# A change to a kernel

A Trainium2 kernel in raw Bass. Each change is traced through the code before it is run; then its result is given, and at the end why.

## The inputs

From the reference program:

~~~python
D_MODEL = 1024
BATCH = 1
SEQ = 256
DEPTH = 2
N_META = 16
BLOCK = 128
N_A_LAYERS = DEPTH // 2
N_B_LAYERS = DEPTH - N_A_LAYERS
CONV_WIDTH = 31
N_HEADS = 8
HEAD_DIM = D_MODEL // (2 * N_HEADS)
V_DIM = 2 * HEAD_DIM
ROT_DIM = HEAD_DIM // 4
ROPE_THETA = 500000.0
PEER_HEADS = 8
PEER_KEYS = 128
PEER_EXPERTS = PEER_KEYS * PEER_KEYS
PEER_HALF = 128
PEER_QDIM = 2 * PEER_HALF
PEER_TOPK = 16
PEER_CHUNK = 128
EPS = 1e-6
N_MIXERS = 3
HEAD_DIM_2 = 64
N_HEADS_2 = D_MODEL // HEAD_DIM_2
D_FF = 4 * D_MODEL
ROPE_THETA_2 = 10000.0
NORM_EPS = 1e-6
NEG_INF = -1e30
NSA_KV_GROUPS = 4
NSA_CMP_LEN = 32
NSA_CMP_STRIDE = 16
NSA_CMP_HIDDEN = 4 * HEAD_DIM_2
NSA_SEL_LEN = 64
NSA_TOP_N = 16
NSA_WINDOW = 512
NSA_SEL_QBLOCK = 32
NSA_FORCE_BONUS = 1000.0
FOX_QBLOCK = 128
SWA_KV_HEADS = 2
SWA_WINDOW = 128
BAND_QBLOCK = 128
N_LAYERS_A = len(range(0, DEPTH, N_MIXERS))
N_LAYERS_B = len(range(1, DEPTH, N_MIXERS))
N_LAYERS_C = len(range(2, DEPTH, N_MIXERS))
def setup_inputs(seed=0):
    out = dict(first_inputs(seed))
    for name, value in second_inputs(seed + 1).items():
        if name != "x":
            out[name + "_2"] = value
    return out
def setup_inputs(seed=0):
    import zlib
    import numpy as np
    out = dict(_drawn_inputs(seed))
    spreads = {}
    factors = {'a_norm_g': 8.0,
     'a_pw1_b': 3.706,
     'a_ln_g': 5.103,
     'a_ln_b': 3.687,
     'kv_norm_g': 6.938,
     'b_norm_g': 8.0,
     'b_lambda_k2': 3.258,
     'b_subln_g': 7.771,
     'f_norm_g': 8.0,
     'f_wq': 3.143,
     'f_subkey1': 3.248,
     'f_subkey2': 3.227,
     'f_u': 3.524,
     'f_v': 3.118,
     'final_norm_g': 5.728}
    for name, (base, spread) in spreads.items():
        noise = np.random.default_rng([zlib.crc32(name.encode()), seed]).standard_normal(out[name].shape)
        drawn = base * np.exp(spread * noise) if base else spread * noise
        out[name] = jnp.asarray(drawn.astype(out[name].dtype))
    for name, factor in factors.items():
        out[name] = (out[name] * factor).astype(out[name].dtype)
    return out
~~~

## The kernel

This version passes the check below. Parts that the changes do not touch are left out, as marked.

~~~python
from contextlib import ExitStack
import numpy as np
import concourse.bass as bass
from concourse import mybir
F32 = mybir.dt.float32
F32R = mybir.dt.float32r
U32 = mybir.dt.uint32
I32 = mybir.dt.int32
ALU = mybir.AluOpType
ACT = mybir.ActivationFunctionType
AX_X = mybir.AxisListType.X
P = 128
D = 1024
NC = D // P
META = 16
SEQ = 256
T0 = META + SEQ
MOVED = SEQ - META
NT = SEQ // P
# ... lines 20 to 25 left out
NEG = -1e30
# ... lines 27 to 32 left out
NCMP = (SEQ - CMP_L) // CMP_STEP + 1
GROUPS = 4
SCALE = 0.125
# ... lines 36 to 41 left out
GATHERED = [dict(first=0, dot=5, gelu=24, add=27, every=1), dict(first=META + MOVED, dot=53, gelu=72, add=75, every=1),
            dict(first=META + MOVED, dot=5, gelu=40, add=44, every=2)]
# ... lines 44 to 47 left out
VEC = {}
_at = 0
for _name, _n in VEC_LIST:
    VEC[_name] = _at
    _at += NC * _n
# ... lines 53 to 59 stand in the diff
WARM_LOAD, WARM_SQUARES, WARM_ROOT, WARM_SCALE = 40, 9, 6, 14
WARM_DIFF, WARM_FILL = 20, 6
EXPS_BEFORE = {8: 0, 16: 1}
SECOND_FINISH, SECOND_EVERY, SECOND_TURN = 10, 3, 54
STAGES = [
# ... lines 65 to 110 left out
    for at, (kind, q) in enumerate(STAGES):
# ... lines 112 to 142 left out
def build_program(nc, dram, spill, meta_dram, out):
    stages = lay_out_stages()
    with ExitStack() as ctx:
# ... lines 146 to 149 left out
        def placed(name, shape, at, dt=F32):
# ... lines 151 to 179 left out
        arena_from = (nc.sbuf_base + 31) // 32 * 32
        arena = sb("arena", [P, ARENA])
        banks = ctx.enter_context(nc.psum_tensor("banks", [P, 8, 512], F32))
        cols = {}
        at = 0
# ... lines 185 to 187 left out
        ident, mean_w, iota = cols["ident"], cols["mean_w"], cols["iota"]
# ... lines 189 to 224 left out
        pv.at = max(pv.at, pq.at)
# ... lines 226 to 233 left out
        pv.at = P * KEYS
# ... lines 235 to 253 left out
        av.at = 2 * NC * SEQ + 2 * NC * T0
# ... lines 255 to 258 left out
        av.at = 4 * NC * SEQ + 32 * P + 2 * SEQ + P
# ... lines 260 to 276 left out
        at = cb_at
# ... lines 278 to 284 left out
        at = cc_at
# ... lines 286 to 288 left out
        pair_mask, cmp_mask, cmp_rows = set_c["pair_mask"], set_c["cmp_mask"], set_c["cmp_rows"]
# ... lines 290 to 295 left out
        cc.at = (cc.at + 7) // 8 * 8
        decay_at = cc.at
        kcT, vcT = cc(2, SEQ), cc(2, SEQ)
        fz = Carve(cc.at)(6, SEQ)
        fz_end = cc.at + 6 * SEQ
        gates = cc(NT, 48)
# ... lines 302 to 305 left out
        cc.at = max(cc.at, fz_end)
        rope_out = Carve(cc.at)(3, SEQ)
        pair_p = cc(4, 2 * SEQ)
        cc.at = (cc.at + 7) // 8 * 8
        blocks_at = cc.at
        blocks = [cc(16, GROUPS * NCMP) for _ in range(2)]
        cc.at = max(cc.at, blocks_at + 2 * 2 * 2 * SEQ)
# ... lines 313 to 316 left out
        def rounded(name, at, *dims):
            return nc.alloc_sbuf_tensor_at(name, [P, *dims], F32R, offset=arena_from + 4 * at)
        q_hi, q_lo = rounded("q_hi", 0, NC, SEQ), rounded("q_lo", NC * SEQ, NC, SEQ)
        k_hi, k_lo = rounded("k_hi", 2 * NC * SEQ, NC, SEQ), rounded("k_lo", 3 * NC * SEQ, NC, SEQ)
        dk_hi, dk_lo = rounded("dk_hi", 2 * NC * SEQ, NC, T0), rounded("dk_lo", 2 * NC * SEQ + NC * T0, NC, T0)
        tri_r = rounded("tri_r", tri_at, 3 * P)
# ... lines 323 to 329 stand in the diff
        vc_hi, vc_lo = rounded("vc_hi", cmp_at + 128, 2, 4, P), rounded("vc_lo", cmp_at + 128 + NC * P, 2, 4, P)
        blocks_hi = [rounded(f"blocks_hi{kv}", cmp_at + 128 + kv * 16 * GROUPS * NCMP, 16, GROUPS * NCMP) for kv in range(2)]
# ... lines 332 to 338 stand in the diff
        lam_sum, lam_exp, neg_lam = small[:, 2:4], small[:, 4:6], small[:, 6:7]
        row_max = small[:, 8:14].rearrange("p (a m) -> p a m", a=3)
        neg_max = small[:, 16:22].rearrange("p (a m) -> p a m", a=3)
        row_sum = small[:, 24:30].rearrange("p (a m) -> p a m", a=3)
        sub_ss, sub_root, sub_rstd = (small[:, 44 + 16 * i:60 + 16 * i] for i in range(3))
# ... lines 344 to 398 left out
        rope_hi, qk_hi, zeros_set, masks_rounded = sem("rope_hi"), sem("qk_hi"), sem("zeros_set"), sem("masks_rounded")
        v_hi_ready, decay_hi, decay_split = sem("v_hi_ready"), sem("decay_hi"), sem("decay_split")
        pair_scored, pair_max, pair_exp, pair_coef = (sem(n) for n in ("pair_scored", "pair_max", "pair_exp", "pair_coef"))
        pair_scaled, pair_scaled_pool, pair_turned = (sem(n) for n in ("pair_scaled", "pair_scaled_pool", "pair_turned"))
# ... lines 403 to 456 left out
        class Steps:
            def __init__(self, eng, sem_):
                self.eng, self.sem, self.n = eng, sem_, 0
            def mark(self, ins):
                ins.then_inc(self.sem, 1)
                self.n += 1
                return self.n
            def join(self, n=None):
                self.eng.wait_ge(self.sem, self.n if n is None else n)
            def link(self, ins):
                self.mark(ins)
                self.join()
# ... lines 469 to 486 left out
        def conv_tap(eng, steps, c, w):
# ... lines 488 to 495 left out
            elif w == 1:
                steps.mark(eng.tensor_scalar(o, src, tap, None, ALU.mult))
            else:
                steps.mark(eng.scalar_tensor_tensor(out=o, in0=src, scalar=tap, in1=o, op0=ALU.mult, op1=ALU.add))
            if w == CONV_W - 1:
                steps.join()
                eng.tensor_tensor(sums[0], sums[0], sums[1], ALU.add).then_inc(conv_kept, 1)
# ... lines 503 to 515 left out
        head_sel_ones = scan_ones.broadcast_to([16, SEQ])
# ... lines 517 to 520 left out
        def diff_rope_parts(g):
            return (dk_hi[:, g], dk_lo[:, g]) if g < NC else (q_hi[:, g - NC], q_lo[:, g - NC])
        NSA_SPLIT = [m for m in range(14) if m not in (8, 9)]
        def nsa_rope_parts(m):
            return (q_hi[:, m], q_lo[:, m]) if m < 8 else (k_hi[:, m - 10], k_lo[:, m - 10])
# ... lines 526 to 531 stand in the diff
                for pr in range(8):
                    for b in range(2):
                        units.append(dict(chunk=pr, b=b, k=pr, first=b == 0, last=b == 1, head=2 * pr + b,
                                          v=[(fox_v_hi[:, kt, pr, b], fox_v_lo[:, kt, pr, b]) for kt in range(2)]))
            else:
                for j in range(8):
                    pair = j // 4
                    for i in range(2):
                        for b in range(2):
                            units.append(dict(chunk=j, b=b, k=2 * i + pair, first=b + i == 0, last=b + i == 2,
                                              gate=3 * (4 * (2 * pair + b) + j % 4) + 1 + i,
                                              v=[(nsa_v_hi[:, kt, i, pair, b], nsa_v_lo[:, kt, i, pair, b]) for kt in range(2)]))
            return units
        def block_rows(eng, kv):
            src = (kcT, vcT)[kv]
            dst = blocks[kv].rearrange("p l (g c) -> p l g c", g=GROUPS)
            for g in range(GROUPS):
                rows = slice(64 * (g % 2), 64 * (g % 2) + 64)
                tokens = src[rows, g // 2].rearrange("p (c l f) -> p l f c", l=8, f=2)
                for par in range(2):
                    for half in range(2):
                        ins = eng.tensor_tensor(
                            dst[64 * par:64 * par + 64, 8 * half:8 * half + 8, g],
                            tokens[:, :, par, half:half + NCMP],
                            cmp_pos[rows, kv, par, 8 * half:8 * half + 8].unsqueeze(2).broadcast_to([64, 8, NCMP]), ALU.add)
# ... lines 557 to 563 left out
        def _(sp):
# ... lines 565 to 574 left out
            def dense_stream(s, first, second):
                n0, early = s["n0"], s["early"]
                f0, fused = n0 + early, s["n"] - early
                def chunk(n, i=None):
# ... lines 579 to 586 left out
                def load_in_loop(n, i):
                    sp.wait_ge(lo_ready, plus(2 * (n - CHUNK_SLOTS + 1), i, 16))
                    sp.dma_start(ring[:, slot_of(n), :], chunk(n, i)).then_inc(chunk_landed[slot_of(n)], 16)
# ... lines 590 to 659 left out
        def _(pe):
# ... lines 661 to 1013 left out
            def compress_out():
# ... lines 1015 to 1018 left out
                for pair in range(2):
                    for m in range(2):
                        mm = pe.matmul(banks[:, 5, pair * 64:(pair + 1) * 64], hid_wide[:, m, pair], cmp_w2[:, 1, m],
                                       start=m == 0, stop=m == 1, skip_group_check=True)
                mm.then_inc(cmp_out_summed, 1)
            def attend_pairs(s, units):
                p0, o0, fox = s["p0"], s["o0"], s["kind"] == "fox_attn"
                def cmp_scores():
                    pe.wait_ge(cmp_keys_split, 1)
                    for t in range(NT):
                        for j in range(8):
                            o = banks[:, 5, t * SEQ + j * 32:t * SEQ + (j + 1) * 32]
                            ts = slice(t * P, (t + 1) * P)
                            for n, (q, k) in enumerate(((q_hi, kc_hi), (q_lo, kc_hi), (q_hi, kc_lo))):
                                mm = pe.matmul(o, q[:, j, ts], k[:, j // 4], start=n == 0, stop=n == 2, skip_group_check=True)
                    mm.then_inc(cmp_scored, 1)
                def cmp_turn():
                    pe.wait_ge(cmp_weighed, 1)
                    for pair in range(2):
                        for t in range(NT):
                            at = t * SEQ + pair * P
                            mm = pe.transpose(banks[:, 5, pair * SEQ + t * P:pair * SEQ + (t + 1) * P], cmp_p[:, at:at + P], ident)
                    mm.then_inc(cmp_turned, 1)
                def scores(u):
                    both = units[u:u + 2]
                    if u >= 4:
# ... lines 1045 to 1061 stand in the diff
                def turn(u):
                    pe.wait_ge(pair_scaled, p0 + u + 1)
                    pe.wait_ge(pair_scaled_pool, p0 + u + 1)
                    if u >= 2:
                        pe.wait_ge(pair_lo, p0 + u - 1)
                    for n, at in enumerate((SEQ + P, 0, SEQ)):
                        mm = pe.transpose(banks[:, 2 + u % 2, n * P:(n + 1) * P], pair_p[:, u % 4, at:at + P], ident)
                    mm.then_inc(pair_turned, 1)
                def weigh(u):
                    un = units[u]
                    pe.wait_ge(pair_lo, p0 + u + 1)
                    if un["first"] and un["chunk"] >= 2:
                        pe.wait_ge(out_lo, o0 + un["chunk"] - 1)
                    o = banks[:, 4 + un["chunk"] % 2, 0:SEQ]
                    first = un["first"]
                    if not fox and un["last"]:
                        if u == 3:
                            pe.wait_ge(cmp_pT_ready, 1)
                        pair, r = un["chunk"] // 4, un["chunk"] % 4
                        for v, p in ((vc_hi, cmp_pT_hi), (vc_hi, cmp_pT_lo), (vc_lo, cmp_pT_hi)):
                            pe.matmul(o, v[:, pair, r], p[:, pair], start=False, stop=False, skip_group_check=True)
                    for kt, (vh, vl) in enumerate(un["v"]):
                        at = SEQ if kt == 0 else 0
                        ph, pl = (pair_pT[:, u % 2, i, at:at + SEQ] for i in range(2))
                        for n, (v, p) in enumerate(((vh, ph), (vh, pl), (vl, ph))):
                            mm = pe.matmul(o, v, p, start=first, stop=un["last"] and kt == 1 and n == 2, skip_group_check=True)
# ... lines 1088 to 1092 left out
                for u in range(len(units) + 4):
# ... lines 1094 to 1097 left out
                    if u == 0:
# ... lines 1099 to 1101 left out
                        pe.wait_ge(zeros_set, 3 if fox else 2)
# ... lines 1103 to 1110 left out
            def attend_diff(s):
                n_units = NT * HEADS
                def scores(u):
# ... lines 1114 to 1118 left out
                    for n, (q, k) in enumerate(((q_hi, dk_hi), (q_lo, dk_hi), (q_hi, dk_lo))):
                        for c in range(2):
                            o, rows = banks[:, 2 * (u % 2) + c, 0:T0], slice(64 * c, 64 * c + 64)
# ... lines 1122 to 1199 left out
        def _(act):
# ... lines 1201 to 1349 left out
                    act.wait_ge(tile_scores, stages[s["at"] + 1]["pt0"] + 1)
                    act.activation(dst, src, ACT.Copy, scale=rstd_col[:, 0:1]).then_inc(scores_stored, 1)
            def peer_select(s):
# ... lines 1353 to 1374 left out
                def exps(i):
                    act.wait_ge(tops_ready, s["pt0"] + i + 1)
                    ex = tile_tk[i]["ex"]
                    act.activation(ex, ex, ACT.Exp).then_inc(exps_ready, 1)
# ... lines 1379 to 1382 left out
                def copy_gathered_picks():
                    rows = slice(MOVED - P, MOVED - P + META)
                    for name, src in (("expert", pk["pickedi"].rearrange("p (h j) -> p h j", h=HEADS)), ("weight", pk["gate"])):
                        act.dma_start(meta_dram[name].rearrange("h t j -> t h j"), src[rows]).then_inc(gathered_picks_stored, 16)
# ... lines 1387 to 1516 left out
            def diff_lambda():
                act.wait_ge(lam_steps, 1)
                act.activation(lam_exp, lam_sum, ACT.Exp).then_inc(lam_steps, 1)
            def nsa_proj(s):
# ... lines 1521 to 1532 left out
                act.activation(ident_r[:, :], ident, ACT.Copy).then_inc(masks_rounded, 1)
# ... lines 1534 to 1540 left out
                act.wait_ge(zeros_set, 1)
# ... lines 1542 to 1547 left out
                act.activation(gates[:, :, :], banks[:, 4:6, 0:48], ACT.Sigmoid).then_inc(gates_ready, 1)
            def nsa_compress(s):
# ... lines 1550 to 1572 left out
                for b in range(2):
                    rows = slice(64 * b, 64 * b + 64)
                    src = banks[rows, 4, 0:n].rearrange("p (a b n) -> p a b n", a=2, b=2)[:, :, b]
                    ins = act.activation(kc_hi[rows, :, 16 * b:16 * b + NCMP], src, ACT.Copy)
# ... lines 1577 to 1581 left out
            def attend_pairs(s, units):
                p0, o0, fox = s["p0"], s["o0"], s["kind"] == "fox_attn"
                def cmp_exps():
                    act.wait_ge(cmp_shifted, 1)
                    act.activation(cmp_p, cmp_p, ACT.Exp, scale=SCALE).then_inc(cmp_exp, 1)
                def cmp_round():
                    act.wait_ge(cmp_turned, 1)
                    act.activation(cmp_pT_hi[:, :, :].rearrange("p a t -> p (a t)"), banks[:, 5, :], ACT.Copy)\
                        .then_inc(cmp_pT_hi_ready, 1)
                def exps(u):
                    act.wait_ge(pair_max, p0 + u + 1)
# ... lines 1593 to 1599 stand in the diff
                def round_turned(u):
                    act.wait_ge(pair_turned, p0 + u + 1)
                    if u >= 2:
                        act.wait_ge(pair_weighed, p0 + u - 1)
                    act.activation(pair_pT[:, u % 2, 0, P:2 * SEQ], banks[:, 2 + u % 2, 0:3 * P], ACT.Copy).then_inc(pair_hi, 1)
                def round_out(u):
                    c = units[u]["chunk"]
                    act.wait_ge(pair_weighed, p0 + u + 1)
                    act.activation(x_hi[:, c, META:T0], banks[:, 4 + c % 2, 0:SEQ], ACT.Copy).then_inc(out_hi, 1)
                for u in range(len(units) + 5):
                    if u == 4 and not fox:
                        cmp_round()
                    if 3 <= u < len(units) + 3:
                        round_turned(u - 3)
                    if u < len(units):
# ... lines 1615 to 1617 left out
                    if u >= 5 and units[u - 5]["last"]:
                        round_out(u - 5)
            def attend_diff(s):
# ... lines 1621 to 1630 left out
                def store(u):
                    full = len(diff_unit(u)[3]) * P
# ... lines 1633 to 1635 left out
                    act.activation(probsT[:, u % 2, 0:full], banks[:, 4 + u % 2, 0:full], ACT.Copy).then_inc(turned_stored, 1)
# ... lines 1637 to 1657 left out
            def fox_proj(s):
# ... lines 1659 to 1663 left out
                act.wait_ge(forget_parts, 1)
                steps.link(act.activation(fz[0:16, 1], fz[0:16, 0], ACT.Abs))
                steps.link(act.activation(fz[0:16, 1], fz[0:16, 1], ACT.Exp, scale=-1.0))
                act.activation(fz[0:16, 2], fz[0:16, 1], ACT.Ln, bias=1.0).then_inc(forget_abs, 1)
                for m in range(16, 24):
# ... lines 1669 to 1676 stand in the diff
                    for half in range(2):
                        src = banks[:, 2 * i + half, :].rearrange("p (r b d) -> p r b d", r=4, b=2)
                        for b in range(2):
                            ins = act.activation(fox_v_hi[:, i, 4 * half:4 * half + 4, b, 64 * b:64 * b + 64], src[:, :, b], ACT.Copy)
# ... lines 1681 to 1683 left out
            for s in stages:
# ... lines 1685 to 1695 left out
                elif kind == "q_proj":
                    one = diff_round(s, NC)
                    act.activation(tri_r[:, :], set_b["tri_wide"], ACT.Copy)
                    act.activation(ident_r[:, :], ident, ACT.Copy).then_inc(masks_rounded, 1)
# ... lines 1700 to 1713 left out
        def _(dve):
# ... lines 1715 to 1772 left out
            def norm_add(s):
                tk_ = tok_slice(SEQ)
                by = invert_roots(s["su0"], SEQ)
                for c in range(0, NC, 2):
# ... lines 1777 to 1780 left out
                    dve.tensor_tensor(h[:, c, tk_], h[:, c, tk_], mo[:, c], ALU.add).then_inc(h_final, 1)
            def conv_in(s):
                dve.wait_ge(taps_landed, 16)
                for p_ in range(8):
# ... lines 1785 to 1789 left out
                    dve.scalar_tensor_tensor(out=glu_u[:, p_, CONV_W - 1:], in0=banks[:, (2 * p_) % 4, 0:T0],
                                             scalar=vec("a_pw1_b", 0, p_), in1=glu_sig[:, p_ % 2],
                                             op0=ALU.add, op1=ALU.mult).then_inc(glu_done, 1)
                for c, w in dve_taps_beside(15):
                    conv_tap(dve, steps, c, w)
            def layernorm(s):
                dve.wait_ge(mean_summed, 1)
                steps.link(dve.tensor_copy(mean[:, :], banks[:, 6, 0:T0]))
                for c in range(NC):
                    dve.tensor_tensor(conv_y[:, c], conv_y[:, c], mean[:, :], ALU.subtract).then_inc(centred, 1)
# ... lines 1800 to 1802 left out
            def proj_add(s):
                tk_ = tok_slice(s["tokens"])
                for m in range(8):
# ... lines 1806 to 1808 left out
                    if s["bias"]:
                        ins = dve.scalar_tensor_tensor(out=dst, in0=src, scalar=vec("a_pw2_b", 0, m), in1=dst,
                                                       op0=ALU.add, op1=ALU.add)
                    else:
                        ins = dve.tensor_tensor(dst, src, dst, ALU.add)
# ... lines 1814 to 1830 left out
            def query_top16(j):
                tk, part = tile_tk[0], slice(4 * j, 4 * j + 4)
# ... lines 1833 to 1844 left out
            def peer_select(s):
                tiles, by_pool = peer_token_tiles(s["tokens"]), pool_groups(s)
                def tops(i):
# ... lines 1848 to 1874 left out
                    dve.tensor_tensor(tk["hit"], iota_cand.unsqueeze(1).broadcast_to([P, picks, NCAND]),
                                      flat.unsqueeze(2).broadcast_to([P, picks, NCAND]), ALU.is_equal).then_inc(compared, 1)
# ... lines 1877 to 1922 left out
                        dve.tensor_tensor(pk["gate"], tk["ex"], pk["inv"][:, 0:HEADS].unsqueeze(2).broadcast_to([P, HEADS, TOPK]),
                                          ALU.mult).then_inc(tile_picks, 1)
# ... lines 1925 to 1948 left out
            def dense(s):
# ... lines 1950 to 1958 left out
                def gathered_add(o, j):
# ... lines 1960 to 1966 left out
                    else:
                        dve.wait_ge(meta_row_used, meta_used(o, g))
                        ins = dve.scalar_tensor_tensor(out=meta_x[:, :], in0=meta_row[:, g % 2], scalar=coef[:, j:j + 1],
# ... lines 1970 to 1980 left out
                def gate(b, step):
# ... lines 1982 to 1984 left out
                def gated_rest(b):
                    dve.tensor_tensor(gated_lo[:, b, 0:tokens], act_gated[:, 0:tokens], gated_hi[:, b, 0:tokens].bitcast(F32),
                                      ALU.subtract).then_inc(gated_ready, 1)
# ... lines 1988 to 2061 left out
                if s["what"] == "peer":
                    for b in range(4):
# ... lines 2064 to 2066 left out
                        dve.tensor_tensor(dst, dst, src, ALU.add).then_inc(h_final, 2)
            def rope(s, m_count, tokens, dst, sin, beside=None, followed=0):
                for m in range(m_count):
# ... lines 2070 to 2076 left out
                    dve.tensor_tensor(dst(m), dst(m), rot[:, m % 2, 0:tokens], ALU.add).then_inc(rope_done, 1)
# ... lines 2078 to 2083 left out
                steps.link(dve.tensor_tensor(set_b["rope_sin"], set_b["rope_sin"], rstd[:, :], ALU.mult))
# ... lines 2085 to 2095 left out
            def q_proj(s):
                for j in range(2):
                    steps.link(dve.tensor_tensor(lam_tmp[:, j], lam_vecs[:, 2 * j], lam_vecs[:, 2 * j + 1], ALU.mult))
                dve.reduce_sum(lam_sum, lam_tmp, AX_X).then_inc(lam_steps, 1)
# ... lines 2100 to 2104 left out
            def nsa_proj(s):
# ... lines 2106 to 2119 left out
                for i in range(NT):
                    dve.wait_ge(v_hi_ready, i + 1)
                    src = banks[:, 2 + i, :].rearrange("p (k a b d) -> p k a b d", k=2, a=2, b=2)
                    for b in range(2):
                        cols = slice(64 * b, 64 * b + 64)
                        ins = dve.tensor_tensor(nsa_v_lo[:, i, :, :, b, cols], src[:, :, :, b],
                                                nsa_v_hi[:, i, :, :, b, cols].bitcast(F32), ALU.subtract)
                    ins.then_inc(nsa_v_split, 1)
            def nsa_compress(s):
# ... lines 2129 to 2135 left out
                for pair in range(2):
                    src = banks[:, 5, pair * 64:(pair + 1) * 64].unsqueeze(1).broadcast_to([P, 8, 64])
                    dve.tensor_tensor(work[:, pair * 512:(pair + 1) * 512].rearrange("p (a d) -> p a d", a=8), src,
                                      cmp_rows.unsqueeze(2).broadcast_to([P, 8, 64]), ALU.mult).then_inc(cmp_wide_ready, 1)
                dve.wait_ge(cmp_hi_ready, 1)
                for b in range(2):
                    rows, cols = slice(64 * b, 64 * b + 64), slice(16 * b, 16 * b + NCMP)
                    src = banks[rows, 4, 0:GROUPS * NCMP].rearrange("p (a b n) -> p a b n", a=2, b=2)[:, :, b]
                    ins = dve.tensor_tensor(kc_lo[rows, :, cols], src, kc_hi[rows, :, cols].bitcast(F32), ALU.subtract)
                ins.then_inc(cmp_keys_split, 1)
                for pair in range(2):
                    dve.wait_ge(cmp_hi_ready, pair + 2)
                    dve.tensor_tensor(vc_lo[:, pair].rearrange("p r c -> p (r c)"), work[:, pair * 512:(pair + 1) * 512],
                                      vc_hi[:, pair].rearrange("p r c -> p (r c)").bitcast(F32), ALU.subtract)
            def attend_pairs(s, units):
                p0, o0, fox = s["p0"], s["o0"], s["kind"] == "fox_attn"
                maps = [P, 32, 16]
                by_map = cmp_p.rearrange("p (m n) -> p m n", n=16)
                def cmp_shift():
                    dve.wait_ge(cmp_scored, 1)
                    for t in range(NT):
                        half = slice(t * SEQ, (t + 1) * SEQ)
                        mask = cmp_mask[:, t * 16:(t + 1) * 16].unsqueeze(1).broadcast_to([P, 16, 16])
                        steps.link(dve.tensor_tensor(cmp_p[:, half].rearrange("p (m n) -> p m n", n=16),
                                                     banks[:, 5, half].rearrange("p (m n) -> p m n", n=16), mask, ALU.add))
                    steps.link(dve.reduce_max(cmp_max, by_map, AX_X))
                    dve.tensor_tensor(by_map, by_map, cmp_max.unsqueeze(2).broadcast_to(maps), ALU.subtract)\
                       .then_inc(cmp_shifted, 1)
                def cmp_weigh():
                    dve.wait_ge(cmp_exp, 1)
                    steps.link(dve.reduce_sum(cmp_sum, by_map, AX_X))
                    steps.link(dve.reciprocal(cmp_coef, cmp_sum))
                    for t in range(NT):
                        at = cmp_coef[:, 16 * t:16 * t + 16].rearrange("p (a r b) -> p a r b", a=2, r=4)
                        gate = gates[:, t, :].rearrange("p (a b r f) -> p a r b f", a=2, b=2, r=4)[:, :, :, :, 0]
                        steps.link(dve.tensor_tensor(at, at, gate, ALU.mult))
                    dve.tensor_tensor(by_map, by_map, cmp_coef.unsqueeze(2).broadcast_to(maps), ALU.mult).then_inc(cmp_weighed, 1)
                def cmp_rest():
                    dve.wait_ge(cmp_pT_hi_ready, 1)
                    dve.tensor_tensor(cmp_pT_lo[:, :, :].rearrange("p a t -> p (a t)"), banks[:, 5, :],
# ... lines 2176 to 2196 stand in the diff
                                      pair_pT[:, u % 2, 0, P:2 * SEQ].bitcast(F32), ALU.subtract).then_inc(pair_lo, 1)
                def out_rest(u):
                    c = units[u]["chunk"]
                    dve.wait_ge(out_hi, o0 + c + 1)
# ... lines 2201 to 2210 stand in the diff
                        cmp_weigh()
                    if u == 4 and not fox:
                        cmp_rest()
                    if 3 <= u < len(units) + 3:
                        turned_rest(u - 3)
                    if u >= 5 and units[u - 5]["last"]:
                        out_rest(u - 5)
            def attend_diff(s):
                n_units = NT * HEADS
                def maxima(u):
                    nk = diff_unit(u)[2]
                    dve.wait_ge(scores_ready, u + 1)
                    steps.link(dve.reduce_max(row_max[:, u % 3], banks[:, 2 * (u % 2):2 * (u % 2) + 2, 0:nk], AX_X))
                    dve.tensor_scalar(neg_max[:, u % 3], row_max[:, u % 3], -SCALE, None, ALU.mult).then_inc(max_ready, 1)
                def mix(u):
                    nk = diff_unit(u)[2]
                    dve.wait_ge(exp_done, u + 1)
                    steps.link(dve.reciprocal(recips[:, u], row_sum[:, u % 3]))
# ... lines 2229 to 2231 left out
                    dve.scalar_tensor_tensor(out=first, in0=second, scalar=ratios[:, u:u + 1], in1=first,
                                             op0=ALU.mult, op1=ALU.add).then_inc(maps_mixed, 1)
# ... lines 2234 to 2246 left out
                steps.link(dve.reciprocal(sub_rstd, sub_root))
                dve.wait_ge(o_kept, n_units)
                for half in range(2):
                    for t in range(NT):
                        o = o_tok[:, t, half * 512:(half + 1) * 512].rearrange("p (h e) -> p h e", e=P)
                        at = t * HEADS + 4 * half
                        dve.tensor_tensor(o, o, sub_rstd[:, at:at + 4].unsqueeze(2).broadcast_to([P, 4, P]), ALU.mult)\
                           .then_inc(sub_scaled, 1)
                for b in range(4):
                    dve.wait_ge(out_hi, 2 * b + 2)
                    dve.scalar_tensor_tensor(out=x_lo[:, 2 * b:2 * b + 2, META:T0],
                                             in0=banks[:, b, :].rearrange("p (c t) -> p c t", c=2), scalar=subln_gain,
                                             in1=x_hi[:, 2 * b:2 * b + 2, META:T0].bitcast(F32),
                                             op0=ALU.mult, op1=ALU.subtract).then_inc(out_lo, 2)
            def fox_proj(s):
                for m in range(16):
# ... lines 2263 to 2265 left out
                    dve.tensor_tensor(lo, banks[:, m % 4, 0:SEQ], hi.bitcast(F32), ALU.subtract).then_inc(bank_free, 1)
                dve.wait_ge(forget_summed, 1)
                steps.link(dve.tensor_scalar(fz[0:16, 0], banks[0:16, 4, 0:SEQ], forget_b[0:16, 0:1], None, ALU.add))
                dve.tensor_scalar(fz[0:16, 3], fz[0:16, 0], 0.0, None, ALU.min).then_inc(forget_parts, 1)
                dve.wait_ge(forget_abs, 1)
                steps.link(dve.tensor_tensor(fz[0:16, 3], fz[0:16, 3], fz[0:16, 2], ALU.subtract))
                steps.link(dve.tensor_tensor_scan(fz[0:16, 2], head_sel_ones, fz[0:16, 3], 0.0, ALU.mult, ALU.add))
                dve.tensor_scalar(fz[0:16, 4], fz[0:16, 2], -1.0 / SCALE, None, ALU.mult).then_inc(decay_split, 1)
# ... lines 2274 to 2282 stand in the diff
                        src = banks[:, 2 * i + half, :].rearrange("p (r b d) -> p r b d", r=4, b=2)
                        for b in range(2):
                            at = (slice(None), i, slice(4 * half, 4 * half + 4), b, slice(64 * b, 64 * b + 64))
                            dve.tensor_tensor(fox_v_lo[at], src[:, :, b], fox_v_hi[at].bitcast(F32), ALU.subtract)
# ... lines 2287 to 2322 left out
        def _(pool):
# ... lines 2324 to 2358 left out
            def presum(s):
                tk_ = tok_slice(s.get("tokens", SEQ))
                for c in range(1, NC - 2):
                    pool.wait_ge(squares_ready, s["sq0"] + c + 1)
                    ins = pool.tensor_tensor(squares[:, 0, tk_], squares[:, 0, tk_], squares[:, c, tk_], ALU.add)
# ... lines 2364 to 2366 left out
            def norm_add(s):
                for j in range(NC // 2):
                    c = 2 * j + 1
                    pool.wait_ge(mo_scaled, s["hp0"] + j + 1)
                    pool.tensor_tensor(h[:, c, META:T0], h[:, c, META:T0], mo[:, c], ALU.add).then_inc(h_final_pool, 1)
            def sum_taps(list_):
                for c, w in list_:
# ... lines 2374 to 2380 left out
                    if w == CONV_W - 1:
                        steps.join()
                        pool.tensor_tensor(sums[0], sums[0], sums[1], ALU.add).then_inc(conv_kept, 1)
# ... lines 2384 to 2417 left out
            def peer_topk(s):
                tiles = peer_token_tiles(s["tokens"])
                def codes(i):
# ... lines 2421 to 2427 left out
                    for a, na, nb in CAND_ROWS:
                        o = tk["code"][:, :, at:at + na * nb].rearrange("p h (a b) -> p h a b", b=nb)
                        ins = pool.tensor_tensor(o, f[:, :, 0, a:a + na].unsqueeze(3).broadcast_to([P, nh, na, nb]),
# ... lines 2431 to 2433 left out
                def hits(i):
# ... lines 2435 to 2438 left out
                    for hd in range(HEADS):
                        code = tk["code"][:, hd].unsqueeze(1).broadcast_to([P, TOPK, NCAND])
                        ins = pool.tensor_tensor(hit4[:, hd], hit4[:, hd], code, ALU.mult)
# ... lines 2442 to 2462 left out
            def diff_rest(g):
                hi, lo = diff_rope_parts(g)
                pool.wait_ge(rope_hi, g + 1)
                pool.tensor_tensor(lo, diff_rope_dst(g), hi.bitcast(F32), ALU.subtract).then_inc(rope_lo, 1)
# ... lines 2467 to 2471 left out
            def nsa_rest(m):
                if m in NSA_SPLIT:
                    hi, lo = nsa_rope_parts(m)
                    pool.wait_ge(rope_hi, 2 * NC + NSA_SPLIT.index(m) + 1)
                    pool.tensor_tensor(lo, nsa_rope_dst(m), hi.bitcast(F32), ALU.subtract).then_inc(rope_lo, 1)
            def nsa_zeros():
                for v in (nsa_v_hi, nsa_v_lo):
                    pool.memset(v[:, :, :, :, :, :].rearrange("p k a b c d -> p (k a b c d)").bitcast(F32), 0.0)
                for k in (kc_hi, kc_lo):
                    pool.memset(k[:, :, :].bitcast(F32), 0.0)
# ... lines 2482 to 2489 stand in the diff
            def attend_pairs(s, units):
                for u in range(len(units)):
                    pool.wait_ge(pair_coef, s["p0"] + u + 1)
                    row = pair_p[:, u % 4, SEQ:2 * SEQ]
                    pool.tensor_scalar(row, row, pair_coef_[:, u % 4, 1:2], None, ALU.mult).then_inc(pair_scaled_pool, 1)
# ... lines 2495 to 2534 left out
                    steps.link(pool.tensor_tensor(set_b["rope_cos"], set_b["rope_cos"], rstd[:, :], ALU.mult))
# ... lines 2536 to 2559 left out
def rope_constants(rotated, half, theta, n_tokens, first=0):
    inv = np.float32(theta) ** (-np.arange(0, rotated, 2, dtype=np.float32) / np.float32(rotated))
    ang = np.arange(n_tokens, dtype=np.float32)[:, None] * inv.astype(np.float32)[None, :]
    cos = np.ones((P, n_tokens), np.float32)
    sin = np.zeros((P, n_tokens), np.float32)
    mat = np.zeros((P, P), np.float32)
# ... lines 2566 to 2572 left out
def shape_constants():
    q = np.arange(P)
    ident = np.eye(P, dtype=np.float32)
    iota = np.broadcast_to(np.arange(P, dtype=np.float32), (P, P))
    tri = np.where(q[None, :] <= q[:, None], 0.0, NEG).astype(np.float32)
    meta_sum = (q[:, None] % META == np.arange(META)[None, :]).astype(np.float32)
    a = np.concatenate([ident, np.full((P, P), 1.0 / D, np.float32), iota, meta_sum], axis=1)
    m, c, s = rope_constants(16, 8, 500000.0, T0)
    none = np.zeros((P, P), np.float32)
    b = np.concatenate([m, c, s, none, tri, none], axis=1)
    m, c, s = rope_constants(64, 32, 10000.0, SEQ)
# ... lines 2584 to 2590 stand in the diff
def kernel(**inputs):
    import concourse.bacc as _bacc
    from concourse.bass_utils import run_bass_kernel_spmd as _run
    g = {k: np.asarray(v) for k, v in inputs.items()}
    def by_chunk(w):
# ... lines 2596 to 2602 left out
    arrays["x"] = feature_major(np.concatenate([g["meta_tokens"], g["x"][0]], axis=0))
    arrays["vecs"] = np.concatenate([g[n].reshape(k * NC, P) for n, k in VEC_LIST], axis=0).T
    arrays["taps"] = g["a_dw_w"].reshape(CONV_W * NC, P).T
    arrays["const_a"], arrays["const_b"], arrays["const_c"] = shape_constants()
    arrays["subkeys"] = np.stack([g["f_subkey1"], g["f_subkey2"]], axis=1).reshape(4, KEYS, P).transpose(2, 0, 1)
    nsa, fox = g["nsa_w_in_2"][0], g["fox_w_in_2"][0]
    arrays["const_c"] = np.concatenate([
        arrays["const_c"], nsa[:, 2560:2608].reshape(NC, P, 48).transpose(1, 0, 2).reshape(P, -1),
        fox[:, 3072:3088].reshape(NC, P, 16).transpose(1, 0, 2).reshape(P, -1)], axis=1)
    arrays["forget_b"] = g["fox_b_f_2"].reshape(16, 1)
    lam = np.stack([g[f"b_lambda_{n}"][0] for n in ("q1", "k1", "q2", "k2")])
    arrays["lam_vecs"] = np.repeat(lam[None], P, axis=0)
# ... lines 2615 to 2617 left out
    arrays["cmp_w2d"] = np.concatenate([w2[0], w2[0]], axis=2).transpose(1, 0, 2)
# ... lines 2619 to 2664 left out
~~~

## The check

Each version is built for the chip and then run in the instruction-level simulator with its race detector on. The run must end, and the outputs must be finite and agree with the reference within bounds. A version can fail by a data race, a semaphore race, a deadlock, NaN or inf, wrong values, a read of memory that it has not written, or a refusal by the build. The simulator fills memory that was never written with NaN and refuses most reads of bytes that still belong to an earlier tile.

## Change 1, to the kernel above

~~~diff
--- before.py
+++ after.py
@@ -53,7 +53,7 @@
 NVEC = _at
 CONST_A = [("ident", P), ("mean_w", P), ("iota", P), ("meta_sum", META)]
 CONST_B = [("rope_mat", P), ("rope_cos", T0), ("rope_sin", T0), ("tri_wide", 3 * P)]
-CONST_C = [("rope_mat", P), ("rope_cos", SEQ), ("rope_sin", SEQ), ("pair_mask", 2 * SEQ), ("cmp_mask", NT * 16), ("row_ok", 2),
+CONST_C = [("rope_mat", P), ("rope_cos", SEQ), ("rope_sin", SEQ), ("pair_mask", SEQ), ("cmp_mask", NT * 16), ("row_ok", 2),
            ("cmp_rows", 8), ("gate_w", NC * 48), ("forget_w", NC * 16)]
 EARLY_FIRST, EARLY_BESIDE = 20, 12
 EARLY = (EARLY_FIRST + EARLY_BESIDE,) * 2
@@ -323,7 +323,7 @@
         v_at = 4 * NC * SEQ
         fox_v_hi, fox_v_lo = rounded("fox_v_hi", v_at, 2, 8, 2, P), rounded("fox_v_lo", cmp_at, 2, 8, 2, P)
         nsa_v_hi, nsa_v_lo = rounded("nsa_v_hi", v_at, 2, 2, 2, 2, P), rounded("nsa_v_lo", v_at + 16 * P, 2, 2, 2, 2, P)
-        mask_r = rounded("mask_r", v_at + 32 * P, 2 * SEQ)
+        mask_r = rounded("mask_r", v_at + 32 * P, SEQ)
         ident_r = rounded("ident_r", v_at + 32 * P + 2 * SEQ, P)
         pair_pT = rounded("pair_pT", blocks_at, 2, 2, 2 * SEQ)
         kc_hi, kc_lo = rounded("kc_hi", cmp_at, 2, 32), rounded("kc_lo", cmp_at + 64, 2, 32)
@@ -332,7 +332,8 @@
         blocks_lo = [rounded(f"blocks_lo{kv}", blocks_at + kv * 16 * GROUPS * NCMP, 16, GROUPS * NCMP) for kv in range(2)]
         cmp_pT_hi = rounded("cmp_pT_hi", cmp_at + 128 + 2 * NC * P, 2, SEQ)
         cmp_pT_lo = rounded("cmp_pT_lo", cmp_at + 128 + 2 * NC * P + 2 * SEQ, 2, SEQ)
-        decay = nc.alloc_sbuf_tensor_at("decay", [16, 2, 2 * SEQ], F32R, offset=arena_from + 4 * decay_at)
+        decay = nc.alloc_sbuf_tensor_at("decay", [48, SEQ + P], F32R, offset=arena_from + 4 * decay_at)
+        head_sel = nc.alloc_sbuf_tensor_at("head_sel", [48, 16], F32R, offset=arena_from + 4 * (decay_at + SEQ + P))
         pair_row_max, pair_neg_max, pair_row_sum, pair_coef_ = (att_small[:, i] for i in range(4))
         cmp_max, cmp_sum, cmp_coef = (cmp_small[:, i] for i in range(3))
         eps = small[:, 0:1]
@@ -526,6 +527,8 @@
         hid_tok = pair_p[0:GROUPS * NCMP, 3, :].rearrange("p (kv f) -> p kv f", kv=2)
         def score_bank(u):
             return (6, 7, 0, 1)[u % 4]
+        def score_cols(t):
+            return slice(0, SEQ) if t else slice(SEQ, SEQ + P)
         def pair_units(kind):
             units = []
             if kind == "fox_attn":
@@ -1045,17 +1048,16 @@
                         pe.wait_ge(pair_exp, p0 + u - 2)
                     for i, un in enumerate(both):
                         o = banks[:, score_bank(u + i), :]
-                        pe.matmul(o, ident_r[:, :], mask_r[:, :], start=True, stop=False, skip_group_check=True)
+                        pe.matmul(o[:, P:P + SEQ], ident_r[:, :], mask_r[:, :], start=True, stop=False, skip_group_check=True)
                         if fox:
-                            sel = ident_r[0:16, un["head"]:un["head"] + 1].broadcast_to([16, P])
-                            for part in range(2):
-                                pe.matmul(o, sel, decay[:, part], start=False, stop=False, skip_group_check=True)
+                            sel = head_sel[:, un["head"]:un["head"] + 1].broadcast_to([48, P])
+                            pe.matmul(o[:, 0:SEQ + P], sel, decay[:, :], start=False, stop=False, skip_group_check=True)
                     for t in range(NT):
                         ts = slice(t * P, (t + 1) * P)
                         for n, (q, k) in enumerate(((q_hi, k_hi), (q_lo, k_hi), (q_hi, k_lo))):
                             for i, un in enumerate(both):
                                 o, rows = banks[:, score_bank(u + i), :], slice(64 * un["b"], 64 * un["b"] + 64)
-                                mm = pe.matmul(o[:, t * SEQ:(t + 1) * SEQ], q[rows, un["chunk"], ts], k[rows, un["k"]],
+                                mm = pe.matmul(o[:, score_cols(t)], q[rows, un["chunk"], ts], k[rows, un["k"], 0:(t + 1) * P],
                                                start=False, stop=t == 1 and n == 2, skip_group_check=True)
                                 if t == 1 and n == 2:
                                     mm.then_inc(pair_scored, 1)
@@ -1593,7 +1595,7 @@
                     if u >= 4:
                         act.wait_ge(pair_turned, p0 + u - 3)
                     for t, n in enumerate((P, SEQ)):
-                        ins = act.activation(pair_p[:, u % 4, t * SEQ:t * SEQ + n], banks[:, score_bank(u), t * SEQ:t * SEQ + n], ACT.Exp,
+                        ins = act.activation(pair_p[:, u % 4, t * SEQ:t * SEQ + n], banks[:, score_bank(u), score_cols(t)], ACT.Exp,
                                              bias=pair_neg_max[:, u % 4, t:t + 1], scale=SCALE,
                                              accum_out=pair_row_sum[:, u % 4, t:t + 1])
                     ins.then_inc(pair_exp, 1)
@@ -1669,8 +1671,9 @@
                     follow(split_hi, act, s["n0"] + m)
                     if m == 18:
                         act.wait_ge(decay_split, 1)
-                        act.activation(decay[:, 0].rearrange("p (a t) -> p a t", a=2),
-                                       fz[0:16, 4].unsqueeze(1).broadcast_to([16, 2, SEQ]), ACT.Copy).then_inc(decay_hi, 1)
+                        act.wait_ge(zeros_set, 3)
+                        act.activation(decay[0:16, 0:SEQ], fz[0:16, 4], ACT.Copy)
+                        act.activation(decay[0:16, SEQ:SEQ + P], fz[0:16, 4, 0:P], ACT.Copy).then_inc(decay_hi, 1)
                 act.wait_ge(half_used, 2 * (s["n0"] + 24))
                 act.wait_ge(zeros_set, 3)
                 for i in range(NT):
@@ -2176,21 +2179,27 @@
                                       cmp_pT_hi[:, :, :].rearrange("p a t -> p (a t)").bitcast(F32), ALU.subtract)\
                        .then_inc(cmp_pT_ready, 1)
                 def maxima(u):
-                    dve.wait_ge(pair_scored, p0 + u + 1)
-                    steps.link(dve.reduce_max(pair_row_max[:, u % 4], banks[:, score_bank(u), :].rearrange("p (t k) -> p t k", t=2), AX_X))
-                    dve.tensor_scalar(pair_neg_max[:, u % 4], pair_row_max[:, u % 4], -SCALE, None, ALU.mult).then_inc(pair_max, 1)
+                    both = slice(u % 4, u % 4 + 2)
+                    dve.wait_ge(pair_scored, p0 + u + 2)
+                    for t in range(NT):
+                        steps.mark(dve.reduce_max(pair_row_max[:, both, t], banks[:, score_bank(u):score_bank(u) + 2, score_cols(t)], AX_X))
+                    steps.join()
+                    dve.tensor_scalar(pair_neg_max[:, both], pair_row_max[:, both], -SCALE, None, ALU.mult).then_inc(pair_max, 2)
                 def scale_rows(u):
-                    cf = pair_coef_[:, u % 4]
-                    dve.wait_ge(pair_exp, p0 + u + 1)
+                    both = slice(u % 4, u % 4 + 2)
+                    cf = pair_coef_[:, both]
+                    dve.wait_ge(pair_exp, p0 + u + 2)
                     if fox:
-                        dve.reciprocal(cf, pair_row_sum[:, u % 4]).then_inc(pair_coef, 1)
+                        dve.reciprocal(cf, pair_row_sum[:, both]).then_inc(pair_coef, 2)
                     else:
-                        steps.link(dve.reciprocal(cf, pair_row_sum[:, u % 4]))
+                        steps.link(dve.reciprocal(cf, pair_row_sum[:, both]))
                         n = units[u]["gate"]
-                        dve.tensor_tensor(cf, cf, gates[:, :, n], ALU.mult).then_inc(pair_coef, 1)
-                    dve.wait_ge(pair_coef, p0 + u + 1)
-                    dve.tensor_scalar(pair_p[:, u % 4, 0:P], pair_p[:, u % 4, 0:P], cf[:, 0:1], None, ALU.mult)\
-                       .then_inc(pair_scaled, 1)
+                        gate = gates[:, :, n:n + 13:12].rearrange("p t b -> p b t")
+                        dve.tensor_tensor(cf, cf, gate, ALU.mult).then_inc(pair_coef, 2)
+                    dve.wait_ge(pair_coef, p0 + u + 2)
+                    for i in range(2):
+                        dve.tensor_scalar(pair_p[:, u % 4 + i, 0:P], pair_p[:, u % 4 + i, 0:P], cf[:, i, 0:1], None, ALU.mult)\
+                           .then_inc(pair_scaled, 1)
                 def turned_rest(u):
                     dve.wait_ge(pair_hi, p0 + u + 1)
                     dve.tensor_tensor(pair_pT[:, u % 2, 1, P:2 * SEQ], banks[:, 2 + u % 2, 0:3 * P],
@@ -2201,10 +2210,10 @@
                     dve.tensor_tensor(x_lo[:, c, META:T0], banks[:, 4 + c % 2, 0:SEQ], x_hi[:, c, META:T0].bitcast(F32),
                                       ALU.subtract).then_inc(out_lo, 1)
                 for u in range(len(units) + 5):
-                    if u < len(units):
+                    if u < len(units) and u % 2 == 0:
                         maxima(u)
-                    if 1 <= u < len(units) + 1:
-                        scale_rows(u - 1)
+                    if 2 <= u < len(units) + 2 and u % 2 == 0:
+                        scale_rows(u - 2)
                     if u == 1 and not fox:
                         cmp_shift()
                     if u == 2 and not fox:
@@ -2274,9 +2283,9 @@
                 for m in range(16, 24):
                     follow(split_lo, dve, s["n0"] + m)
                 dve.wait_ge(decay_hi, 1)
-                dve.tensor_tensor(decay[:, 1].rearrange("p (a t) -> p a t", a=2),
-                                  fz[0:16, 4].unsqueeze(1).broadcast_to([16, 2, SEQ]),
-                                  decay[:, 0].rearrange("p (a t) -> p a t", a=2).bitcast(F32), ALU.subtract)
+                dve.tensor_tensor(head_sel[:, :], ident[0:48, 0:16], ident[0:48, 32:48], ALU.add)
+                dve.tensor_tensor(decay[32:48, 0:SEQ], fz[0:16, 4], decay[0:16, 0:SEQ].bitcast(F32), ALU.subtract)
+                dve.tensor_tensor(decay[32:48, SEQ:SEQ + P], fz[0:16, 4, 0:P], decay[0:16, SEQ:SEQ + P].bitcast(F32), ALU.subtract)
                 for i in range(NT):
                     for half in range(2):
                         dve.wait_ge(v_hi_ready, NT + 2 * i + half + 1)
@@ -2482,8 +2491,8 @@
                 pool.memset(hid_wide, 0.0).then_inc(zeros_set, 1)
             def fox_zeros():
                 for v in (fox_v_hi, fox_v_lo):
-                    ins = pool.memset(v[:, :, :, :, :].rearrange("p k r b d -> p (k r b d)").bitcast(F32), 0.0)
-                ins.then_inc(zeros_set, 1)
+                    pool.memset(v[:, :, :, :, :].rearrange("p k r b d -> p (k r b d)").bitcast(F32), 0.0)
+                pool.memset(decay[:, :].bitcast(F32), 0.0).then_inc(zeros_set, 1)
             def unseen_zeros():
                 pool.wait_ge(cmp_out_summed, 1)
                 pool.memset(pair_pT[:, :, :, 0:P].bitcast(F32), 0.0).then_inc(zeros_set, 1)
@@ -2584,7 +2593,7 @@
     ends = np.arange(16) * CMP_STEP + CMP_L - 1
     cmp_mask = np.concatenate([np.where(ends[None, :] <= (t * P + q)[:, None], 0.0, NEG) for t in range(NT)], axis=1)
     row_ok = np.repeat((q >= CMP_L - 1).astype(np.float32)[:, None], 2, axis=1)
-    pair_mask = np.concatenate([tri, np.full((P, P), NEG, np.float32), np.zeros((P, P), np.float32), tri], axis=1)
+    pair_mask = np.concatenate([tri, tri], axis=1)
     cmp_rows = (q[:, None] // 16 == np.arange(8)[None, :]).astype(np.float32)
     cc = np.concatenate([m, c, s, pair_mask, cmp_mask.astype(np.float32), row_ok, cmp_rows], axis=1)
     return tuple(np.ascontiguousarray(x, dtype=np.float32) for x in (a, b, cc))
~~~

### Trace

1. Hunks in order.
 - CONST_C: `pair_mask` goes from 512 to 256 columns.
 - `mask_r`: 256 columns; `ident_r` keeps its offset.
 - `decay` becomes [48, 384]; the new `head_sel` is [48, 16] at `decay_at + 384`.
 - `score_cols`: t=1 takes columns 0:256, t=0 takes 256:384.
 - PE `scores`: the mask goes to columns 128:384, one decay matmul covers 0:384, and q·k has 128 or 256 keys.
 - ACT `exps` reads `score_cols(t)`.
 - ACT `fox_proj` waits `zeros_set` 3 and makes two copies into `decay[0:16]`.
 - DVE `maxima` and `scale_rows` work on two units, with increments of 2.
 - The DVE loop makes those calls on even trips only, with lag 2.
 - DVE `fox_proj` writes `head_sel` and `decay[32:48]`.
 - Pool `fox_zeros` also clears `decay`.
 - `pair_mask` is `[tri, tri]`.

2. Does the mask meet the right scores? The mask matmul writes `o[:, P:P + SEQ]`, columns 128:384. Columns 128:256 are keys 128..255 for query tile 1, which need tri. Columns 256:384 are keys 0..127 for tile 0, also tri. Columns 0:128 are keys 0..127 for tile 1, wholly visible, so no mask is due. The host builds `[tri, tri]`, 256 wide, matching CONST_C and `mask_r`. The copy into `mask_r` is not printed; both of its sides now have 256 columns.

3. Columns 0:128 are not written by the `start=True` matmul. Does the next write add to stale sums? The Trainium skill's PSUM page says the first matmul's flag clears the bits over the whole 2 KiB bank, whatever bytes it writes, and that a later matmul overwrites where the bit is clear. In nsa, the t=1, n=0 product overwrites 0:128 and adds on 128:256; n=1 and n=2 add. In fox, the decay matmul overwrites 0:128 first and adds on 128:384. Each bank has its own unit (6 and 7, or 0 and 1), and all written quadrants are the same 128 partitions. The sums are right.

4. Decay contents. Row h of `decay[0:16]` is the rounded part, rows 16:32 are zero, and rows 32:48 the rest. `head_sel` is `ident[0:48, 0:16] + ident[0:48, 32:48]`: rows 0:16 give I, rows 16:32 give 0, rows 32:48 give I. Column h picks rows h and 32+h, so hi+lo of head h comes out. Columns 0:256 carry tokens 0..255 and 256:384 carry 0..127, the same order as `score_cols`. Operands: lhsT [48,128], rhs [48,384], output 384 fp32 in one bank. Legal.

5. Who writes every byte of `decay` before PE reads? Pool clears all 48 rows and increments `zeros_set` to 3. ACT has `act.wait_ge(zeros_set, 3)` before its copies, and `decay_hi` follows the second copy. DVE waits `decay_hi`, writes `head_sel`, then the two pieces of 32:48. Their two SBUF inputs, `fz[0:16, 4]` and `decay[0:16]`, both start in quadrant 0, so the Vector page's two-quadrant hang does not apply; the output starts at partition 32. The old `decay[:, 1]` write had no increment of its own, so the unprinted PE wait that covered it must stand on a later DVE increment. The new writes sit at the same place in the DVE queue and are covered too.

6. Space for them: `decay` plus `head_sel` take 400 words from `decay_at`, where `kcT, vcT` take 1024; `fz` starts after. Does Pool's memset land on live `kcT`/`vcT`? Those are read for block rows in compression. `fox_zeros` already overwrites the `fox_v_lo` bytes, where `kc_hi` and `vc_hi` live, and `fox_v_hi`, where nsa's v lives, so it must follow the nsa attention. Its call site is left out.

7. Can the earlier ACT wait at m==18 hang? It needs Pool's third `zeros_set`; the printed `fox_zeros` and `unseen_zeros` hold no wait on fox's projection. The rest of the Pool sequence is not printed. No cycle shows.

8. `maxima`, u=0: both = 0:2, banks 6:8, wait `p0 + 2`. PE's `scores(0)` increments `pair_scored` for units 0 and 1 at t=1, n=2. Each reduce has input [P,2,128] or [P,2,256] and output [P,2]. Two marks, then a join, then `neg_max` with increment 2. u=2: slots 2:4, banks 0:2, wait 4. Last fox pair u=14: slots 2:4, banks 0:2, wait 16. ACT's waits of u+1 are met in order by one engine. For slot reuse at u=4, PE waited `pair_exp` p0+2, so exps 0 and 1 have read the banks and `neg_max`. ACT does not touch either bank before the paired maximum is done.

9. `exps`: t=0 copies 128 columns from 256:384 to `pair_p` 0:128; t=1 copies 256 from 0:256 to 256:512. `turn` still reads SEQ+P, 0 and SEQ, so layout downstream is unchanged.

10. `scale_rows`: u=0 runs at trip 2 and waits `pair_exp` p0+2. Gates: n and n+12 are b=0 and b=1, since b adds 3·4. Largest n is 3·11+2 = 35, so the slice ends at 48. Rearranged to [P, b, t], it matches `cf`. Reuse of `pair_coef_` at u=4 waits exps 4 and 5, which wait turns 0 and 1, which wait Pool's scaling of units 0 and 1. `row_sum` slots are rewritten by the same exps, after the reciprocal. Ordered.

11. The lag is the place for a hang. Unit 0's scaling now follows `maxima(2)`, which needs `scores(2)`. If PE ran `turn(0)` before `scores(2)`, neither would go on. PE's loop body is left out. What is printed: the loop has `len(units) + 4` trips, so weigh appears to lag 4. ACT rounds at lag 3, which fits a turn at lag 2 or 3. With lag 2 and scores first, PE trip 2 issues `scores(2)`, DVE passes `maxima(2)`, exps 0 and 1 are done, `scale_rows(0)` runs, then `turn(0)`.

12. Middle trip, k=6: `maxima(6)` needs `scores(6)`, which waits `pair_exp` 4. `scale_rows(4)` needs exps 4 and 5; exp 5 needs turn 1, scaled at trip 2. `turned_rest(3)` needs turn 3, scaled at trip 4. At k=5, `turned_rest(2)` needs turn 2, scaled at trip 4. Last: trip 16 scales units 14 and 15, and trips 17 and 18 take their rests. No cycle under that order.

13. The nsa extras: trip 1's `cmp_shift` no longer follows a scaling; it needs only `cmp_scored`. Trip 2's `cmp_weigh` follows `maxima(2)` as before, so `cmp_turn` already had to come after `scores(2)`. Scaling unit 0 in front of it needs exps 0 and 1, whose maxima come from trip 0. This closes.

14. Weighing: the arithmetic, bits, slots and increments all agree. The riskiest new access is the unmasked 0:128 strip, closed by `start=True` on the mask matmul of the same bank. What remains open is the unseen PE lag of `turn` and the place of `fox_zeros`; the printed lines favour an order without a cycle. A pass is forecast, with a hang the likeliest alternative.

Verdict before the run: it passes the check (chance of passing: 83 in 100).

### Result

The version failed with a data race.

~~~text
PsumBankConflict: PSUM bank conflict (core 0): PE WRITE(banks) and the earlier PE WRITE(banks) both use PSUM bank 7, partitions 0-31, and nothing orders them: the earlier instruction is PE instruction #18104 and engine PE is only synchronized with PE instructions through #18100. PSUM collision: two Tensor Engine matmuls from different row tiles (stationary operands at SBUF partitions 0 and 64, tiling mode 64x128) write the same PSUM bank quadrant (partitions 0-127 and 0-127) without ordering. The PE array runs different row tiles of one tiling mode concurrently; on trn2 this is NRT error 1004 (PSUM_COLLISION) at 4 or more fp32 columns per matmul and silently wrong sums at 1-2 columns.
Prior Instruction I-12507 :  PE Matmult out=[dt.float32@banks_set+3584:[[4096, 128], [1, 384]]] in=[dt.float32r@decay_73_set:[[384, 48], [1, 384]], dt.float32r@head_sel_74_set+1:[[16, 48], [0, 128]]] start_tensor_calc=False stop_tensor_calc=False tile_size=(64, 128) tile_position=(0, 0) 
Current Instruction I-12509 :  PE Matmult out=[dt.float32@banks_set+3840:[[4096, 128], [1, 128]]] in=[dt.float32r@k_hi_51_set+131072:[[2048, 64], [1, 128]], dt.float32r@q_hi_49_set+131072:[[2048, 64], [1, 128]]] start_tensor_calc=False stop_tensor_calc=False tile_size=(64, 128) tile_position=(64, 0) 
~~~

## Trying a fix

The message names two PE writes to bank 7 with no order between them. The earlier, I-12507, is unit 1's decay matmul, with its stationary `head_sel` at partition 0; the later, I-12509, is unit 1's first score product, with `q_hi` and `k_hi` at partition 64. Both run in mode 64x128. The change stacked both decay parts into 48 contraction rows, giving a 64-row tile at position 0; unit 1 has b = 1, so its product takes rows 64:128. One mode, two row tiles, one bank. `decay` and `head_sel` at [48, ...] set it off. The decay matmul must leave that mode. Contracting 128 rows, like the mask matmul already used before these products, does so and keeps one matmul; splitting it at partitions 0 and 32 would make two row tiles again.

~~~diff
--- before.py
+++ after.py
@@ -333,6 +333,6 @@
         cmp_pT_hi = rounded("cmp_pT_hi", cmp_at + 128 + 2 * NC * P, 2, SEQ)
         cmp_pT_lo = rounded("cmp_pT_lo", cmp_at + 128 + 2 * NC * P + 2 * SEQ, 2, SEQ)
-        decay = nc.alloc_sbuf_tensor_at("decay", [48, SEQ + P], F32R, offset=arena_from + 4 * decay_at)
-        head_sel = nc.alloc_sbuf_tensor_at("head_sel", [48, 16], F32R, offset=arena_from + 4 * (decay_at + SEQ + P))
+        decay = nc.alloc_sbuf_tensor_at("decay", [P, SEQ + P], F32R, offset=arena_from + 4 * decay_at)
+        head_sel = nc.alloc_sbuf_tensor_at("head_sel", [P, 16], F32R, offset=arena_from + 4 * (decay_at + SEQ + P))
         pair_row_max, pair_neg_max, pair_row_sum, pair_coef_ = (att_small[:, i] for i in range(4))
         cmp_max, cmp_sum, cmp_coef = (cmp_small[:, i] for i in range(3))
@@ -1051,5 +1051,5 @@
                         pe.matmul(o[:, P:P + SEQ], ident_r[:, :], mask_r[:, :], start=True, stop=False, skip_group_check=True)
                         if fox:
-                            sel = head_sel[:, un["head"]:un["head"] + 1].broadcast_to([48, P])
+                            sel = head_sel[:, un["head"]:un["head"] + 1].broadcast_to([P, P])
                             pe.matmul(o[:, 0:SEQ + P], sel, decay[:, :], start=False, stop=False, skip_group_check=True)
                     for t in range(NT):
@@ -2284,5 +2284,5 @@
                     follow(split_lo, dve, s["n0"] + m)
                 dve.wait_ge(decay_hi, 1)
-                dve.tensor_tensor(head_sel[:, :], ident[0:48, 0:16], ident[0:48, 32:48], ALU.add)
+                dve.tensor_tensor(head_sel[:, :], ident[:, 0:16], ident[:, 32:48], ALU.add)
                 dve.tensor_tensor(decay[32:48, 0:SEQ], fz[0:16, 4], decay[0:16, 0:SEQ].bitcast(F32), ALU.subtract)
                 dve.tensor_tensor(decay[32:48, SEQ:SEQ + P], fz[0:16, 4, 0:P], decay[0:16, SEQ:SEQ + P].bitcast(F32), ALU.subtract)
~~~

The decay matmul now spans all 128 rows, so it shares no 64-row mode with the score products. Rows 16:32 and 48:128 are zero in `head_sel` and in `decay`, which Pool's memset clears whole, so the sums stay the same. The column footprint stays 400 words. The new risk is the memset's reach into partitions 48:128, where an unprinted reader could still be live; another fault later in the fox attention could also have been hidden. Both look unlikely. Chance of passing: 88 in 100.

The patched version passed the check.

The run confirms the repair: the message is gone, and no fault it may have hidden showed. The patch cures the fault, since the decay matmul is no longer a 64-row tile. It keeps the single merged matmul and gives up nothing of the change. The sentence that the decay matmul must leave the mode is too strict: a wait on its completion before unit 1's first score product would also order the two writes. The forecast's zero rows hold on recount. The patched version was not run on a chip.

## Why change 1 failed

The rule is in the message and in the Trainium skill's PSUM page: matmuls from different row tiles of one tiling mode may run at once, so issue order on PE does not keep them apart in a bank and quadrant. Before the change each decay matmul contracted 16 rows at partition 0; that likely took a smaller tile, hence another mode than the 64-row products, though its tile size is not printed.

On silicon the page gives error 1004 for such a pair at four or more fp32 columns; these write 384 and 128.

The trace in hindsight. Step 4 went wrong: "lhsT [48,128], rhs [48,384], output 384 fp32 in one bank. Legal." It tested shape and bank size and never asked which rows of the array 48 rows occupy.

Step 3 treated the decay write and the q·k writes after it purely as a question of accumulate bits, and did not ask whether two matmuls issued in sequence on one engine can meet in a bank. Its "The sums are right" is therefore not assured for fox units with b = 1.

The printed code was enough to raise the question: `broadcast_to([48, P])` needs more than one 32-row strip, and `rows = slice(64 * un["b"], 64 * un["b"] + 64)` puts b=1 in the other 64-row tile, with no wait between the two writes.

Step 14 ranked the 0:128 strip riskiest and a hang the likeliest failure; the strip's accumulate bits have no part in the fault. The counts in steps 8 to 12 stand on recount, and the patched version passes with those lines unchanged.

To carry over. When a change alters the contraction rows of a matmul, their start partition or the bank it writes, work out its row tile and tiling mode, and check every matmul that writes the same PSUM bank and quadrant from another row tile of that mode with no wait between the two.
